# A change to a kernel

A Trainium2 kernel in Tile. Each change is traced through the code before it is run; then its result is given, and at the end why.

## The inputs

From the reference program:

~~~python
D_MODEL = 1024
BATCH = 1
SEQ = 1024
DEPTH = 1
NSA_HEADS = 8
NSA_KV_GROUPS = 2
NSA_HPG = NSA_HEADS // NSA_KV_GROUPS
NSA_HEAD_DIM = 64
N_NSA_BRANCH = 3
CMP_LEN = 32
CMP_STRIDE = 16
CMP_HIDDEN = 128
SLC_LEN = 64
SLC_TOPK = 16
WINDOW = 512
Q_BLOCK = 128
FORCE_SCORE = 1.0e4
GLA_HEADS = 4
GLA_DK = 64
GLA_DV = 128
GLA_GATE_RANK = 16
GLA_GATE_TAU = 16.0
GLA_CHUNK = 64
ROPE_THETA = 500000.0
ROPE_DIM = NSA_HEAD_DIM // 4
D_FF = (8 * D_MODEL + 3 * 256 - 1) // (3 * 256) * 256
EPS = 1e-6
NEG_INF = -1e30
NSA_Q_COLS = NSA_HEADS * NSA_HEAD_DIM
NSA_KV_COLS = N_NSA_BRANCH * 2 * NSA_KV_GROUPS * NSA_HEAD_DIM
NSA_GATE_COLS = NSA_HEADS * N_NSA_BRANCH
GLA_QK_COLS = GLA_HEADS * GLA_DK
GLA_V_COLS = GLA_HEADS * GLA_DV
MERGE_COLS = 2 * D_MODEL
IN_COLS = NSA_Q_COLS + NSA_KV_COLS + NSA_GATE_COLS + 2 * GLA_QK_COLS + 2 * GLA_V_COLS + GLA_GATE_RANK + MERGE_COLS
kernel_name = 'hybrid_nsa_gla_gated_merge_block'
_drawn_inputs = setup_inputs
def setup_inputs(seed: int = 0) -> dict:
    key = jax.random.key(seed)
    ks = jax.random.split(key, 20)
    L = DEPTH
    def nrm(k, shape, scale):
        return jax.random.normal(k, shape, jnp.float32) * scale
    flat_blk = CMP_LEN * NSA_HEAD_DIM
    return {
        'x': nrm(ks[0], (BATCH, SEQ, D_MODEL), 1.0),
        'norm_mix': 1.0 + nrm(ks[1], (L, D_MODEL), 0.02),
        'w_in': nrm(ks[2], (L, D_MODEL, IN_COLS), D_MODEL ** -0.5),
        'cmp_pe_k': nrm(ks[3], (L, CMP_LEN, NSA_HEAD_DIM), 0.1),
        'cmp_pe_v': nrm(ks[4], (L, CMP_LEN, NSA_HEAD_DIM), 0.1),
        'cmp_k_w1': nrm(ks[5], (L, flat_blk, CMP_HIDDEN), flat_blk ** -0.5),
        'cmp_k_w2': nrm(ks[6], (L, CMP_HIDDEN, NSA_HEAD_DIM), CMP_HIDDEN ** -0.5),
        'cmp_v_w1': nrm(ks[7], (L, flat_blk, CMP_HIDDEN), flat_blk ** -0.5),
        'cmp_v_w2': nrm(ks[8], (L, CMP_HIDDEN, NSA_HEAD_DIM), CMP_HIDDEN ** -0.5),
        'gla_gate_w2': nrm(ks[9], (L, GLA_GATE_RANK, GLA_QK_COLS), GLA_GATE_RANK ** -0.5),
        'gla_gate_b': nrm(ks[10], (L, GLA_QK_COLS), 0.1),
        'gla_norm': 1.0 + nrm(ks[11], (L, GLA_DV), 0.02),
        'w_up_nsa': nrm(ks[12], (L, NSA_Q_COLS, D_MODEL), NSA_Q_COLS ** -0.5),
        'w_up_gla': nrm(ks[13], (L, GLA_V_COLS, D_MODEL), GLA_V_COLS ** -0.5),
        'w_out': nrm(ks[14], (L, D_MODEL, D_MODEL), D_MODEL ** -0.5),
        'norm_ffn': 1.0 + nrm(ks[15], (L, D_MODEL), 0.02),
        'w_ffn_gate': nrm(ks[16], (L, D_MODEL, D_FF), D_MODEL ** -0.5),
        'w_ffn_up': nrm(ks[17], (L, D_MODEL, D_FF), D_MODEL ** -0.5),
        'w_ffn_down': nrm(ks[18], (L, D_FF, D_MODEL), D_FF ** -0.5),
        'norm_final': 1.0 + nrm(ks[19], (D_MODEL,), 0.02),
    }
def setup_inputs(seed=0):
    import zlib
    import numpy as np
    out = dict(_drawn_inputs(seed))
    spreads = {}
    factors = {'norm_mix': 3.578,
     'cmp_pe_k': 8.0,
     'cmp_pe_v': 20.92,
     'gla_gate_b': 3.536,
     'gla_norm': 7.603,
     'norm_ffn': 11.771,
     'norm_final': 8.021}
    for name, (base, spread) in spreads.items():
        noise = np.random.default_rng([zlib.crc32(name.encode()), seed]).standard_normal(out[name].shape)
        drawn = base * np.exp(spread * noise) if base else spread * noise
        out[name] = jnp.asarray(drawn.astype(out[name].dtype))
    for name, factor in factors.items():
        out[name] = (out[name] * factor).astype(out[name].dtype)
    return out
~~~

## The kernel

This version passes the check below. Parts that the changes do not touch are left out, as marked.

~~~python
from collections import deque
from contextlib import ExitStack
import numpy as np
import concourse.bass as bass
import concourse.tile as tile
from concourse import mybir
from concourse._compat import with_exitstack
F32 = mybir.dt.float32
F32R = mybir.dt.float32r
BF = mybir.dt.bfloat16
U8 = mybir.dt.uint8
AF = mybir.ActivationFunctionType
OP = mybir.AluOpType
# ... lines 14 to 24 left out
NP, MH = NF // 2, NM // 2
# ... lines 26 to 65 left out
class Fill:
# ... lines 67 to 78 left out
    def cost(self):
        return sum(c for c, _ in self.q)
# ... lines 81 to 90 left out
class Plan:
    def __init__(self, brs, fill, unit):
        self.fill, self.unit = fill, unit
        self.t, self.free = 0.0, dict(A=0.0, D=0.0, P=0.0)
# ... lines 95 to 99 left out
        self.prep = deque()
        self.known = {}
        seen = None
        for b in brs:
            if (b.g, b.i) != seen:
                seen = (b.g, b.i)
                self.prep.append((*seen, len(self.scores)))
            for fn, n in b.scores():
                self.scores.append((b, fn, n))
            b.ready = None
            ts = b.turns()
            for k, (fn, n) in enumerate(ts):
                self.turns.append((b, fn, n, k == len(ts) - 1))
        n = len(self.scores)
        self.prep = deque((g, i, n - k) for g, i, k in self.prep)
# ... lines 115 to 117 left out
    def prepare(self):
        u = self.prep.popleft()[:2]
        self.unit(*u)
        t = self.on("D", self.t, 600.0)
        t = self.on("P", t, 2300.0)
        t = self.on("A", t + COPIED, 600.0)
        self.known[u] = self.on("P", t, 1300.0)
    def score_at(self):
# ... lines 126 to 129 left out
        if self.prep and len(self.scores) <= self.prep[0][2] + PREP:
# ... lines 131 to 135 left out
    def score(self):
# ... lines 137 to 149 left out
        self.s.append((u if b.br else t) + LAT)
# ... lines 151 to 162 left out
    def turn(self):
# ... lines 164 to 169 left out
        self.tb.append(t + LAT)
        self.tb.sort()
        self.pend.append((t + LAT, later, n, b, last))
        if last and b.br:
            self.p += [self.t + LAT] * (1 if b.nkb <= PAIR else 2)
    def value_at(self):
        if not self.pend:
            return None
        t, _, _, b, _ = self.pend[0]
        return max(t, self.o) if b.br == 0 and b.j == 0 else t
    def value(self):
        _, later, n, b, last = self.pend.popleft()
# ... lines 182 to 185 left out
    def run(self):
        ops = dict(T=(self.turn_at, self.turn), S=(self.score_at, self.score), P=(self.value_at, self.value))
# ... lines 188 to 206 left out
def layer_kernel(ctx, tc, a, outT):
    nc = tc.nc
    V, S, P, PE, SP = nc.vector, nc.scalar, nc.gpsimd, nc.tensor, nc.sync
# ... lines 210 to 213 left out
    wpool = tc.alloc_tile_pool(name="wp", bufs=1)
# ... lines 215 to 241 left out
    def big(nm, dt=F32, shape=(1024,)):
        return sb.tile([128, *shape], dt, name=nm, tag="c", bufs=NBIG)
    def prob(nm, dt=F32, shape=(1024,)):
        return sb.tile([128, *shape], dt, name=nm, tag="p", bufs=4)
    def row(nm, dt=F32, shape=(1024,)):
        return rows.tile([128, *shape], dt, name=nm, tag="h", bufs=2 * NK)
    def mid(nm, dt=F32, shape=(512,)):
        return cur["pool"].tile([128, *shape], dt, name=nm, tag=cur["tag"], bufs=cur["bufs"])
    def small(nm, dt=F32, shape=(256,)):
        return sb.tile([128, *shape], dt, name=nm, tag="e", bufs=NSMALL)
    def tiny(nm, n, bufs=2):
        return sb.tile([128, n], F32, name=nm, bufs=bufs)
    def f(ap):
        return ap.bitcast(F32)
# ... lines 256 to 272 left out
    def load_consts():
# ... lines 274 to 279 left out
        P.memset(f(w2b), 0.0)
        for o in (0, 32):
            V.tensor_copy(w2b[o:o + 17, :], t[0:17, :])
        V.tensor_tensor(w2b[64:81, :], t[0:17, :], f(w2b[0:17, :]), OP.subtract)
# ... lines 284 to 290 left out
    def part(src, wh, wl, eng=None, wf=None, dma=SP.dma_start):
        n = src.shape[1]
        wf = (wpool.tile([128, 512], F32, name="wf", bufs=3) if wf is None else wf)[:, :n]
        dma(wf, src)
        S.activation(wh, wf, AF.Copy)
        (eng or V).tensor_tensor(wl, wf, f(wh), OP.subtract)
    def raw_half(src, o, dma=SP.dma_start):
        n = min(4, src.shape[1] - o)
        wf = wpool.tile([128, 512], F32, name="wf", bufs=3)[:, :128 * n]
        dma(wf, src[:, o:o + n, :].rearrange("p a b -> p (a b)"))
        return wf, n
    def half_parts(wf, n):
        wh = wpool.tile([128, 4, 128], F32R, name="wh", bufs=3)
        wl = wpool.tile([128, 4, 128], F32R, name="wl", bufs=3)
        th, tl = [t[:, :n, :].rearrange("p a b -> p (a b)") for t in (wh, wl)]
        S.activation(th, wf, AF.Copy)
        P.tensor_tensor(tl, wf, f(th), OP.subtract)
        return wh, wl
    def half_weights(src, o, dma=SP.dma_start):
        return half_parts(*raw_half(src, o, dma))
    def three(ps, wh, wl, xh, xl, first, last):
        PE.matmul(ps, wh, xh, start=first, stop=False)
        PE.matmul(ps, wh, xl, start=False, stop=False)
        PE.matmul(ps, wl, xh, start=False, stop=last)
    def dense(jobs, two=True, per=1, ready=None):
        w, out = dict(ready or {}), []
        todo = deque((n, o) for n, job in enumerate(jobs) for o in range(0, job[0].shape[1], 4) if (n, o) not in w)
        raw = deque()
        def fetch():
            if todo:
                n, o = todo.popleft()
                raw.append(((n, o), raw_half(jobs[n][0], o)))
# ... lines 323 to 329 left out
        def at(n):
            def getw(k):
                wh, wl = w[n, k // 4 * 4]
                return wh[:, k % 4, :], wl[:, k % 4, :]
            return getw
        out += [(0.0, load if i >= len(w) else lambda: None) for i in range(3)]
        for n in range(len(jobs)):
# ... lines 337 to 342 left out
            out.append((0.0, load))
        return out
    def products(getw, bank, xh, xl, w0, evac, fine=False):
        st, out, n = {}, [], len(xh)
        def at(k, i):
            if k + i == 0:
                st["p"] = bank()
            wh, wl = getw(w0 + k)
            w, x = ((wh, xh[k]), (wh, xl[k]), (wl, xh[k]))[i]
# ... lines 352 to 355 left out
        for k in range(n):
            if fine:
                out += [(216.0, lambda k=k, i=i: at(k, i)) for i in range(3)]
            else:
                out.append((648.0, lambda k=k: [at(k, i) for i in range(3)][2]))
# ... lines 361 to 370 left out
        S.activation(q, q, AF.Exp, scale=-0.5)
        V.tensor_mul(v, v, q)
        V.tensor_mul(v, v, q)
        V.scalar_tensor_tensor(r, v, 1.5, q, op0=OP.add, op1=OP.mult)
    def diagonals(r):
        n, part, out = r.shape[1], r, []
        for i in range(2):
# ... lines 378 to 382 left out
            out.append(dg.rearrange("p a b -> p (a b)"))
# ... lines 384 to 390 left out
    def log_exp():
        tc.keep_in_program_order(S.preload_act_table_set("natural_log_exp_and_others"))
# ... lines 393 to 395 left out
    def log_sigmoid(out, z, before=None):
# ... lines 397 to 399 left out
        S.activation(out, out, AF.Exp, scale=-1.0)
        S.activation(out, out, AF.Ln, bias=1.0)
        V.scalar_tensor_tensor(out, z, 0.0, out, op0=OP.min, op1=OP.subtract)
# ... lines 403 to 417 left out
    def load(dst, src, fn=None):
        tc.keep_in_program_order(fn() if fn else SP.dma_start(dst, src))
    for k in range(NK):
# ... lines 421 to 424 left out
        wh, wl = wh2[:, k % 2, :384], wl2[:, k % 2, :384]
        with tc.high_priority():
# ... lines 427 to 429 left out
            for hf in range(2):
                x, hi = xf[:, hs(hf)], th[:, hs(hf)]
                S.activation(hi, x, AF.Copy, scale=gains[:, 0, k:k + 1])
                if hf == 0 and k:
                    S.activation(wh, wf, AF.Copy)
                elif hf == 0:
                    V.tensor_copy(wh, wf)
                V.scalar_tensor_tensor(tl[:, hs(hf)], x, gains[:, 0, k:k + 1], f(hi), op0=OP.mult, op1=OP.subtract)
                if hf == 0:
                    if k < 2:
                        V.tensor_tensor(wl, wf, f(wh), OP.subtract)
                    else:
                        tc.keep_in_program_order(P.tensor_tensor(wl, wf, f(wh), OP.subtract))
            if 1 < k < NK - 2:
                tc.keep_in_program_order(P.tensor_add(ssq, ssq, sqs))
        w0.append((wh, wl))
# ... lines 446 to 451 left out
        hh.append(th)
        hl.append(tl)
# ... lines 454 to 467 left out
    for k in range(NK):
        wh, wl = w0[k]
        for hf in range(2):
            if k + hf == 0:
                for i, (w, x) in enumerate(((wh, hhf), (wh, hlf), (wl, hhf))):
# ... lines 473 to 475 left out
            for m in range(3):
                three(acc[2 * m + hf], wh[:, bs(m)], wl[:, bs(m)], hhf[hf][k], hlf[hf][k], k == 0, k == NK - 1)
    for n in range(2):
        S.activation(dst[n], acc[n], AF.Copy)
    for hf in range(2):
        tc.keep_in_program_order(S.activation(ssh[:, hs(hf)], ssq[:, hs(hf)], AF.Copy))
        V.tensor_tensor(ssl[:, hs(hf)], ssq[:, hs(hf)], f(ssh[:, hs(hf)]), OP.subtract)
# ... lines 483 to 503 left out
    P.memset(kc, 0.0)
    vc = [[mcst.tile([128, 128], F32R, name=f"vc{g}{o}") for o in range(2)] for g in range(NG)]
    def compress_job(kv):
        d = {}
        def fetch():
            d["w1"] = [big("w1", shape=(8, 128)) for _ in range(2)]
# ... lines 510 to 514 left out
        fetches.append(fetch)
# ... lines 516 to 529 left out
        def hidden():
# ... lines 531 to 537 left out
            P.memset(hd, 0.0)
# ... lines 539 to 543 left out
        def second():
# ... lines 545 to 554 left out
            for g in range(NG):
                src = ps[0:64, 64 * g:64 * (g + 1)]
                for o, v in enumerate(vc[g]):
                    r = slice(64 * o, 64 * o + 64)
                    tc.keep_in_program_order(V.tensor_scalar(v, ident, 0.0, None, op0=OP.mult))
                    S.activation(v[r, 0:64], src, AF.Copy)
                    V.tensor_tensor(v[r, 64:128], src, f(v[r, 0:64]), OP.subtract)
# ... lines 562 to 566 left out
    def key_job(br):
        def evac(p, hf):
# ... lines 569 to 579 left out
            for g in range(NG):
                r, o = slice(64 * g, 64 * g + 64), slice(64 - 64 * g, 128 - 64 * g)
                k = ks[br][g]
                S.activation(k[r, hs(hf)], kt[r, :], AF.Copy)
                V.tensor_tensor(k[o, hs(hf)], kt[r, :], f(k[r, hs(hf)]), OP.subtract)
        return a["w_t"][6 + br], proj(evac)
    def token_weights(src, ncol, per):
        parts, t = [], {}
        def load(k):
# ... lines 589 to 591 left out
            wh, wl = [w[:, o:o + ncol] for w in t["w"]]
            part(src[:, k, :], wh, wl, wf=mid("wt") if ncol > NA else None)
            parts.append((wh, wl))
        return [(0.0, lambda k=k: [load(k), load(k + 1)]) for k in range(0, NK, 2)], parts
    def token_proj(parts, ncol, evac, after={}):
        for b in range(NB):
            ps = ps_t()[:, :ncol]
            for k, (wh, wl) in enumerate(parts):
                PE.matmul(ps, hh[k][:, bs(b)], wh, start=k == 0, stop=False)
                PE.matmul(ps, hh[k][:, bs(b)], wl, start=False, stop=False)
                PE.matmul(ps, hl[k][:, bs(b)], wh, start=False, stop=k == NK - 1)
            evac(ps, b, rtok[:, b:b + 1])
            for fn in after.get(b, []):
# ... lines 605 to 616 left out
    def evac_a(ps, b, rt):
# ... lines 618 to 621 left out
        S.activation(hi, src, AF.Copy, scale=rt)
        V.scalar_tensor_tensor(lo, src, rt, f(hi), op0=OP.mult, op1=OP.subtract)
    vgd = dr.tile([NB, 128, 512], F32, name="vgd")
    def evac_b(ps, b, rt):
        t = mid("vt")
        S.activation(t, ps, AF.Copy, scale=rt)
# ... lines 628 to 631 left out
    lrT = [small("lrT", F32R) for _ in range(4)]
    for t in lrT:
        for o in range(3):
            P.memset(f(t[32 * o:32 * o + 32, :]), float(o != 1))
    def turn_rank(p):
# ... lines 637 to 639 left out
        for o in (0, 64):
            S.activation(lrT[p][o:o + 16, :], ps[0:16, :256], AF.Copy)
        V.tensor_tensor(lrT[p][32:48, :], ps[0:16, :256], f(lrT[p][0:16, :]), OP.subtract)
    def decay(p):
# ... lines 644 to 648 left out
        S.activation(z, ps, AF.Copy)
        log_sigmoid(lsg[p].rearrange("p a b -> p (a b)"), z)
    st = [[mcst.tile([128, 256], F32, name=f"st{i}{j}") for j in range(2)] for i in range(2)]
    for i in range(2):
        for j in range(2):
            P.memset(st[i][j], 0.0)
# ... lines 655 to 658 left out
    for t in QZ:
        P.memset(t, 0.0)
    def gla_prep(c):
# ... lines 662 to 668 left out
        S.activation(cum.rearrange("p a b -> p (a b)"), ps[:, :256], AF.Copy)
# ... lines 670 to 672 left out
        xq = d["xq"] = [prob("xq", shape=(4, 2, 128)) for _ in range(2)]
        qz = QZ[c % 2]
        for o in range(2):
            r = slice(64 * o, 64 * o + 64)
            tc.keep_in_program_order(S.activation(qz[r, o], d["q"][r], AF.Copy))
        def lv(t, h):
            return t.rearrange("p a (n t) -> p a n t", t=2 * h)
        for g, n in ((0, 4), (1, NLV - 4)):
            for i in range(4 * g, 4 * g + n):
                h = LEVELS[i]
                v = lv(cum, h)
                P.tensor_tensor(lv(xx[g][:, i - 4 * g], h), v,
                                v[:, :, :, h - 1:h].to_broadcast([128, 2, 64 // h, 2 * h]), OP.subtract)
            S.activation(xx[g][:, :n], xx[g][:, :n], AF.Abs)
            S.activation(xx[g][:, :n], xx[g][:, :n], AF.Exp, scale=-1.0)
            for i in range(4 * g, 4 * g + n):
# ... lines 689 to 694 left out
                P.tensor_tensor(x[:, :, :, :h], x[:, :, :, :h], lv(d["k"], h)[:, :, :, :h], OP.mult)
# ... lines 696 to 724 left out
    def gla_out(c):
# ... lines 726 to 733 left out
        S.activation(ot.rearrange("p h t -> p (h t)"), po, AF.Copy)
# ... lines 735 to 737 left out
    def gla_turn(c):
# ... lines 739 to 743 left out
        turned["i"] = S.activation(kt.rearrange("p a b -> p (a b)"), ps[:, :256], AF.Copy)
# ... lines 745 to 755 left out
    after = {2: [lambda: turn_rank(0)], 3: [lambda: decay(0)], 4: [lambda: turn_rank(1)],
             5: [lambda: decay(1), lambda: gla_prep(0)]}
    token_proj(wa, NA, evac_a, after)
    gate = gz
    S.activation(gate, gz, AF.Exp, scale=-1.0)
    V.tensor_scalar(gate, gate, 1.0, None, op0=OP.add)
# ... lines 762 to 805 left out
    qr.append([big(f"qr1{h}", shape=(2, 512)) for h in range(2)])
    TZ, gated_in = {}, set()
    def r_job(h):
        def evac(p, hf):
# ... lines 810 to 813 left out
            P.tensor_tensor(t, t, e, OP.mult)
            gated_in.add((h, hf))
        return a["w_t"][12 + h], proj(evac)
    def squares(h, hf):
# ... lines 818 to 822 left out
        S.activation(qh, sq, AF.Copy)
        P.tensor_tensor(ql, sq, f(qh), OP.subtract)
# ... lines 825 to 828 left out
    for n, (h, hf) in enumerate(pieces):
        if n + 1 < len(pieces):
            ahead.append(squares(*pieces[n + 1]))
# ... lines 832 to 839 left out
        S.activation(nq, ps, AF.Ln, scale=-1.0, bias=eps)
        S.activation(nq, nq, AF.Exp, scale=-0.5)
        S.activation(nv, nq, AF.Square, scale=float(np.sqrt(0.5)))
        V.scalar_tensor_tensor(nv, ps, EPS, nv, op0=OP.subtract, op1=OP.mult)
        V.scalar_tensor_tensor(nq, nv, 1.5, nq, op0=OP.add, op1=OP.mult)
        t = tz[:, 0, :]
        V.scalar_tensor_tensor(t, t, ggain, nq, op0=OP.mult, op1=OP.mult)
# ... lines 847 to 851 left out
    for t, o, n in zip(QZ, (CMS, CMW), (512, 320)):
        t = t.rearrange("p a b c -> p (a b c)")[:, :n]
        SP.dma_start(t, a["consts"][:, o:o + n])
        masks.append(t.bitcast(BF))
# ... lines 856 to 865 left out
    rps, order_rp = deque(), deque(i for _, i in units)
    def unit(g, i):
        d = UN[g, i] = {}
        qt = d["q"] = qr[g][i // 4][:, :, bs(i % 4)]
        while len(rps) < 2 and order_rp:
            k = order_rp.popleft()
            rps.append(small("rp", shape=(2, 128)))
# ... lines 873 to 877 left out
        P.tensor_mul(qa, qt, rp[:, 0:1, :].to_broadcast([128, 2, 128]))
        P.tensor_mul(qb, qb, rp[:, 1:2, :].to_broadcast([128, 2, 128]))
        P.tensor_add(qa, qa, qb)
# ... lines 881 to 887 left out
        S.activation(both[:, :, 0], qq, AF.Copy)
        P.tensor_tensor(both[:, :, 1], qq, f(both[:, :, 0]), OP.subtract)
        d["gt"] = gate[:, i, 12 * g:12 * g + 12].rearrange("p (h b) -> p b h", b=3)
    class Branch:
# ... lines 892 to 934 left out
        def weigh(self, pars, ps, z):
# ... lines 936 to 938 left out
            for i, par in reversed(list(enumerate(pars))):
                p, ri, gi = ps[i], r[:, i:i + 1], UN[self.g, self.i]["gt"][:, self.br, h + i:h + i + 1]
                self.p[par] = p
                if par:
                    V.tensor_mul(ri, ri, gi)
                    S.activation(p, p, AF.Copy, scale=ri)
# ... lines 945 to 974 left out
        def turned(self, pt, c):
            th, tl = mid("pth", F32R), mid("ptl", F32R)
            S.activation(th[:, :c], pt[:, :c], AF.Copy)
            V.tensor_tensor(tl[:, :c], pt[:, :c], f(th[:, :c]), OP.subtract)
# ... lines 979 to 1009 left out
        def finish(self):
# ... lines 1011 to 1016 left out
            S.activation(fo[0:64, :], po[64:128, :], AF.Copy)
            if not end:
                t = mid("fp")
                tc.keep_in_program_order(V.tensor_copy(t[0:64, :], po[0:64, :]))
                po = t
            for par in range(2):
                (V if end else P).tensor_tensor(
# ... lines 1024 to 1030 left out
    def up_job(m):
        def make(getw):
            def evac(p, hf):
                t = mid("zt")
                S.activation(t, p, AF.Copy)
# ... lines 1036 to 1044 left out
    def load_ob(hf, hp):
        for h in (2 * hp, 2 * hp + 1):
            if hf == 0:
                obh.append((row if hp else big)("obh", F32R))
                obl.append((row if hp else big)("obl", F32R))
            th, tl, t = obh[h][:, hs(hf)], obl[h][:, hs(hf)], row("obf", shape=(512,)) if hp else mid("obf")
            SP.dma_start(t, ob2[:, h, hs(hf)])
            S.activation(th, t, AF.Copy)
            P.tensor_tensor(tl, t, f(th), OP.subtract)
# ... lines 1054 to 1063 left out
    for g in range(NG):
        for j in range(2):
            th, tl = big("oah", F32R), big("oal", F32R)
            for hf in range(2):
                if g:
                    S.activation(th[:, hs(hf)], oa[g][hf][:, j, :], AF.Copy)
                else:
                    P.tensor_copy(th[:, hs(hf)], oa[g][hf][:, j, :])
                (V if g else P).tensor_tensor(tl[:, hs(hf)], oa[g][hf][:, j, :], f(th[:, hs(hf)]), OP.subtract)
            oah.append(th)
            oal.append(tl)
# ... lines 1075 to 1085 left out
    for _ in range(2):
# ... lines 1087 to 1090 left out
    mg = [[None] * NK for _ in range(2)]
    merged = []
    def let_merged(m):
        if merged:
            za, hf = merged.pop()
            t = mg[hf][m] = row("mg", F32R, (2, 512))
            tc.keep_in_program_order(S.activation(t[:, 0, :], za, AF.Copy))
            V.tensor_tensor(t[:, 1, :], za, f(t[:, 0, :]), OP.subtract)
    def merge_job(m):
        def make(getw):
            out, ps = [], {}
            for hf in range(2):
                def keep_ps(p, hf=hf):
                    ps[hf] = p
                def evac(p, hf=hf):
# ... lines 1106 to 1108 left out
                    tc.keep_in_program_order(S.activation(zz, zz, AF.Sigmoid))
                    let_merged(m - (hf == 0))
                    if m in UP:
                        P.tensor_tensor(zb, u[:, hs(hf)], zb, OP.mult)
# ... lines 1113 to 1116 left out
                    merged.append((za, hf))
# ... lines 1118 to 1129 left out
    fa = tc.alloc_tile_pool(name="fa", bufs=1, reuse_waits="tile")
    cur.update(pool=fa, tag="t", bufs=23)
    x1d = [[dr.tile([128, 512], F32, name="x1d") for _ in range(NM)] for _ in range(2)]
# ... lines 1133 to 1138 left out
    def out_job(hf, m):
        def make(getw):
            def evac(p):
# ... lines 1142 to 1145 left out
                def squares():
                    tc.keep_in_program_order(S.activation(sq, xv, AF.Square))
# ... lines 1148 to 1152 left out
                last.append(squares)
# ... lines 1154 to 1159 left out
    def split(src, th, tl, eng):
        S.activation(th, src, AF.Copy)
        eng.tensor_tensor(tl, src, f(th), OP.subtract)
    def two_parts(t):
        h, l = mid("sqh", F32R), mid("sql", F32R)
        tc.keep_in_program_order(S.activation(h, t, AF.Copy))
        tc.keep_in_program_order(P.tensor_tensor(l, t, f(h), OP.subtract))
# ... lines 1167 to 1174 left out
    los = []
    def flush_los():
        while los:
            tc.keep_in_program_order(los.pop(0)())
    def block(nm, j, t, eng=V, m=None):
        b = XB[nm, j] = (fa if nm in HOME else rows).tile(
            [128, 2, 512], F32R, name="xt", **(HOME[nm] if nm in HOME else dict(tag="h", bufs=2 * NK)))
        th, tl = b[:, 0, :], b[:, 1, :]
        if m is None:
            tc.keep_in_program_order(S.activation(th, t, AF.Copy))
            los.append(lambda: eng.tensor_tensor(tl, t, f(th), OP.subtract))
        else:
            tc.keep_in_program_order(S.activation(th, t, AF.Copy, scale=gain(m)))
            los.append(lambda: V.scalar_tensor_tensor(tl, t, gain(m), f(th), op0=OP.mult, op1=OP.subtract))
# ... lines 1189 to 1191 left out
    def t1_sum(j):
        t = XN[0, j]
        tc.keep_in_program_order(V.tensor_sub(t, XN[1, j], t))
        tc.keep_in_program_order(S.activation(t, t, AF.Copy, scale=gain(j)))
    def scaled_row(j):
        tc.keep_in_program_order(S.activation(XN[1, j], XN[1, j], AF.Copy, scale=gain(j)))
    def t23_sums(j):
        x = XN[1, MH + j]
        for t in (XN[0, j], XN[1, j]):
            tc.keep_in_program_order(V.scalar_tensor_tensor(t, x, gain(MH + j), t, op0=OP.mult, op1=OP.subtract))
    def t4_sum(j):
        t = XN[0, MH + j]
        tc.keep_in_program_order(
            V.scalar_tensor_tensor(t, t, gain(MH + j), XN[0, j], op0=OP.mult, op1=OP.subtract))
# ... lines 1206 to 1213 left out
    minusr = fa.tile([128, 128], F32R, name="minusr", tag="minusr", bufs=1)
# ... lines 1215 to 1219 left out
        S.activation(q, st, AF.Ln, scale=-1.0 / D, bias=eps)
        S.activation(q, q, AF.Exp, scale=-0.5)
        S.activation(v, q, AF.Square, scale=float(np.sqrt(0.5 / D)))
        half_sums[hf] = st, v, q
    def root_end(hf):
        st, v, q = half_sums.pop(hf)
        V.scalar_tensor_tensor(v, st, D * EPS, v, op0=OP.subtract, op1=OP.mult)
        V.scalar_tensor_tensor(rbc[:, hs(hf)], v, 1.5, q, op0=OP.add, op1=OP.mult)
    class Pair:
# ... lines 1229 to 1231 left out
        def loads(self):
            self.raw = {}
            def one(i, o):
                t = self.raw[f"{i + 1}{o + 1}"] = fa.tile([128, 512], F32, name="wr", tag="wr", bufs=NWR)
# ... lines 1236 to 1240 left out
        def sums(self, nm):
            r = self.raw
            if nm not in r:
                x, y = dict(S1=("21", "22"), S2=("S1", "11"), S3=("11", "21"), S4=("12", "S2"))[nm]
                x, y = self.sums(x), self.sums(y)
                t = r[nm] = fa.tile([128, 512], F32, name="ws", tag="ws", bufs=4)
                V.tensor_tensor(t, x, y, OP.add if nm == "S1" else OP.subtract)
            return r[nm]
        def prep(self, step, eng=P):
            t = self.sums(step[0])
            wh = wpool.tile([128, 512], F32R, name="wh", bufs=3)
            wl = wpool.tile([128, 512], F32R, name="wl", bufs=3)
            split(t, wh, wl, eng)
            self.w = dict(self.w, **{step[0]: (wh, wl)})
        def product(self, nm, x, bank, first, after):
            wh, wl = self.w.pop(nm)
            if first:
                self.ps[bank] = ps_m()
            for k in range(MH):
                xh, xl = XB[x, k][:, 0, :], XB[x, k][:, 1, :]
                ps, c = self.ps[bank], slice(128 * k, 128 * k + 128)
                PE.matmul(ps, wh[:, c], xh, start=first and k == 0, stop=False, skip_group_check=not first)
                PE.matmul(ps, wh[:, c], xl, start=False, stop=False, skip_group_check=not first)
                PE.matmul(ps, wl[:, c], xh, start=False, stop=k == MH - 1, skip_group_check=not first)
        def copy(self, nm, bank):
            t = self.s[nm] = mid("sc")
            S.activation(t, self.ps[bank], AF.Copy)
            let_go()
        def after(self, what):
            s, ps = self.s, self.ps
            if what == "21":
                let_go()
            if what.startswith("copy"):
                self.copy(what[4], what[5])
            if what == "11":
                V.tensor_add(s["1"], ps.pop("B"), s["1"])
                self.done(self.p, "11", s.pop("1"), None)
            elif what == "copy3A":
                P.tensor_tensor(s["3"], s["3"], s.pop("5"), OP.add)
                self.done(self.p, "22", s.pop("3"), None)
            elif what == "12":
                V.tensor_add(s["2"], ps.pop("C"), s["2"])
                self.done(self.p, "12", s.pop("2"), None)
            elif what == "21":
                self.done(self.p, "21", None, ps.pop("A"))
    SEVEN = (("11", "11", "A", True, "copy1A"), ("12", "21", "B", True, "11"), ("S2", "T2", "A", False, "copy2A"),
             ("S1", "T1", "C", True, "copy5C"), ("S3", "T3", "A", False, "copy3A"), ("S4", "22", "C", False, "12"),
             ("22", "T4", "A", False, "21"))
    actd = [[dr.tile([128, 512], F32, name="actd") for _ in range(7)] for _ in range(NP)]
    G, US2 = {}, {}
    def columns(blk):
        return rbc[:, hs(int(blk[1]) - 1)]
    def gated(p, blk, t, ps):
        if t is None:
            t = mid("g")
            V.tensor_mul(t, ps, columns(blk))
        else:
            V.tensor_mul(t, t, columns(blk))
        G[p, blk] = t
        held.append((t, columns(blk)))
    held, busy = deque(), [True]
    def let_go():
        while held:
            t, c = held.popleft()
            tc.keep_in_program_order(S.activation(t, t, AF.Silu))
            tc.keep_in_program_order((V if busy else P).tensor_tensor(t, t, c, OP.mult))
    def raised(p, blk, t, ps):
        let_go()
        g = G.pop((p, blk))
        if t is None:
            t = g
        V.tensor_mul(t, g, t if ps is None else ps)
        U = US2.setdefault(p, {})
        U[blk] = t
        d, dma = actd[p], (S if p == NP - 1 else SP).dma_start
        if blk in ("11", "21", "22"):
            dma(d[dict([("11", 0), ("21", 1), ("22", 5)])[blk]], t)
        if "11" in U and "12" in U:
            t1 = U["T1"] = mid("t1")
            V.tensor_sub(t1, U["12"], U.pop("11"))
            dma(d[3], t1)
        if "22" in U and "T1" in U and "T2" not in U:
            t2 = U["T2"] = mid("t2")
            V.tensor_sub(t2, U["22"], U["T1"])
            dma(d[2], t2)
        if "22" in U and "12" in U:
            t3 = U.pop("12")
            P.tensor_tensor(t3, U.pop("22"), t3, OP.subtract)
            dma(d[4], t3)
        if "21" in U and "T2" in U:
            t4 = mid("t4")
            P.tensor_tensor(t4, U.pop("21"), U["T2"], OP.subtract)
            dma(d[6], t4)
            US2.pop(p)
    pairs = []
    for p in range(NP):
        pairs += [Pair(a["w_gate"], p, gated), Pair(a["w_upf"], p, raised)]
    EARLY, VA, VB, OC = 3, 3, 18, 20
    todo = [(q, s) for q in pairs[:EARLY] for s in SEVEN[:2]]
    todo += [(q, s) for q in pairs[:EARLY] for s in SEVEN[2:]] + [(q, s) for q in pairs[EARLY:] for s in SEVEN]
    loads = deque(pairs)
    def first_loads():
        out = []
        for _ in range(EARLY):
            out.append(loads.popleft().loads())
        return [fns[i] for n in (0, 2) for fns in out for i in (n, n + 1)]
    def placed(work, at):
        for i, cost, fn in sorted(at, key=lambda x: -x[0]):
            work.insert(i, (cost, fn))
        return work
    JOB = 11
    def job(m, o, fn, *args, cost=0.0):
        return 3 + JOB * m + o, cost, lambda: fn(*args)
    work = dense([out_job(0, m) for m in range(NM)], False)
    firsts = deque(first_loads())
    at = [job(m, o, load, None, None, firsts.popleft()) for m in range(2, NM) for o in (3, 8)]
    at += [job(m + 1, 8, first_block, m) for m in range(NM - 1)] + [job(m, 2, flush_los) for m in range(2, NM)]
    fill.add(placed(work, at))
    fill.flush()
    work = dense([out_job(1, m) for m in range(NM)], False)
    at = [job(m, o, flush_los) for m in range(NM) for o in (1, 7)]
    at += [job(0, 2, first_block, NM - 1), job(0, 10, sum_parts, 0), job(1, 6, root, 0, cost=450.0), job(2, 5, root_end, 0)]
    for j in range(MH):
        at += [job(1 + j, 2, t1_sum, j), job(1 + j, 8, last_block, "T1", j), job(2 + j, 2, scaled_row, j)]
    for j in range(MH - 1):
        at += [job(MH + 1 + j, 2, t23_sums, j), job(MH + 1 + j, 8, last_block, "T2", j)]
    at += [job(MH + 2 + j, 6, last_block, "T3", j) for j in range(2)]
    fill.add(placed(work, at))
    fill.flush()
    MAKE = [[] for _ in range(26)]
    for i, fn, *n in ((0, t23_sums, 3), (1, last_block, "T2", 3), (2, t4_sum, 0),
                      (3, last_block, "T3", 2), (3, last_block, "T3", 3), (3, t4_sum, 1), (4, last_block, "22", 0), (4, t4_sum, 2), (4, last_block, "22", 1),
                      (5, last_block, "22", 2), (5, last_block, "22", 3), (5, t4_sum, 3),
                      (6, last_block, "T4", 0), (6, last_block, "T4", 1), (7, last_block, "T4", 2), (7, last_block, "T4", 3),
                      (0, sum_parts, 1), (2, root, 1), (4, root_end, 1)):
        MAKE[i].append((fn, *n))
    def prepare(i):
        if i < len(todo):
# ... lines 1379 to 1385 stand in the diff
    order = ExitStack()
    for i, (q, s) in enumerate(todo):
        if i == 0:
            order.enter_context(tc.manual_schedule(engines={mybir.EngineType.DVE}))
        if i == OC:
# ... lines 1391 to 1401 stand in the diff
    fb = tc.alloc_tile_pool(name="fb", bufs=1, side="right", reuse_waits="tile")
    x1, wd, split_w = {}, {}, {}
    begun_sums = {}
    def first_sum(c):
        st = begun_sums[0, c.start] = ps_m()[:, :c.stop - c.start]
        PE.matmul(st, minus, sums[0][0][:, c], start=True, stop=False)
    minus = fa.tile([128, 128], F32, name="minus", tag="minus", bufs=1)
    V.tensor_scalar(minus, ones, -1.0, None, op0=OP.mult)
    sums = [[], []]
    H = [slice(0, 320), slice(320, 512)]
    def plus(blk, mp, ps, c=slice(0, 512)):
        xv = x1[blk, mp][:, c]
        V.tensor_add(xv, xv, ps[:, c])
    def square(blk, mp, n, add=True, c=slice(0, 512)):
        sq = mid("sq")
        S.activation(sq[:, c], x1[blk, mp][:, c], AF.Square)
        if add and sums[n]:
            V.tensor_add(sums[n][0], sums[n][0], sq)
        else:
            sums[n].append(sq)
    def store(blk, mp, hf, c=slice(0, 512), late=False):
        m = mp + (MH if blk[0] == "2" else 0)
        xv, at = x1[blk, mp][:, c], slice(512 * hf + c.start, 512 * hf + c.stop)
        ins = V.scalar_tensor_tensor(xv, xv, gains[:, 2, m:m + 1], rbc[:, at], op0=OP.mult, op1=OP.mult)
        if late:
            tc.keep_in_program_order(ins)
        (S if c.start and mp % 2 else SP).dma_start(outT[:, m, at], xv)
    room = fb.tile([128, 512], F32, name="wd", tag="wd21", bufs=NP)
    def load_wd(nm, p):
        if (nm, p) not in wd:
            t = wd[nm, p] = room if (nm, p) == ("21", 0) else fb.tile([128, 512], F32, name="wd", tag="wd" + nm, bufs=NP)
            SP.dma_start(t, a["w_down"][p][int(nm[1]) - 1][int(nm[0]) - 1])
        return wd[nm, p]
    def load_x1(blk, mp):
        t = x1[blk, mp] = mid("x1")
        m, hf = mp + (MH if blk[0] == "2" else 0), int(blk[1]) - 1
        SP.dma_start(t, x1d[hf][m])
    def weight(n, p):
        if n == 0 and p < 3:
            t = fa.tile([128, 512], F32, name="wr", tag="wr", bufs=NWR)
            SP.dma_start(t, a["w_down"][p][0][0])
            return t
        w = {nm: load_wd(nm, p) for nm in (("11",), ("21", "22"))[n]} if n < 2 else {}
        if n in (1, 4):
            w12 = fa.tile([128, 512], F32, name="wr", tag="wr", bufs=NWR)
            SP.dma_start(w12, a["w_down"][p][1][0])
        if n == 1:
            V.tensor_add(w["21"], w["21"], w["22"])
            return w12
        if n == 2:
            s2 = load_wd("11", p)
            V.tensor_sub(s2, wd["21", p], s2)
        if n == 4:
            s3 = wd.pop(("21", p))
            V.tensor_sub(wd["11", p], w12, wd["11", p])
            return s3
        return w["11"] if n == 0 else wd[{2: "11", 3: "21", 5: "11", 6: "22"}[n], p]
    def s3_for(p):
        t = wd["21", p] = fb.tile([128, 512], F32, name="wd", tag="wd21", bufs=NP)
        V.tensor_sub(t, wd["22", p], wd["11", p])
    def both_halves(p, eng):
        wh, wl = split_w[p] = [fb.tile([128, 512], F32R, name="wd", tag="wd" + nm, bufs=NP) for nm in ("21", "11")]
        split(weight(6, p), wh, wl, eng)
    kept = {}
    def operands(n, p, h=None):
        if h == 1:
            return *split_w[p], *[t[:, H[1]] for t in kept[p]]
        ar = fa.tile([128, 512], F32, name="ar", tag="wr", bufs=NWR)
        SP.dma_start(ar, actd[p][n])
        nm, tag, bufs = ("xk", "xT3", MH) if h == 0 and p < ALL + MH else ("xb", "xb", 8)
        x = fa.tile([128, 2, 512], F32R, name=nm, tag=tag, bufs=bufs)
        xh, xl = x[:, 0, :], x[:, 1, :]
        if h is None:
            wh = wpool.tile([128, 512], F32R, name="wh", bufs=3)
            wl = wpool.tile([128, 512], F32R, name="wl", bufs=3)
            split(weight(n, p), wh, wl, P)
        else:
            if p not in split_w:
                both_halves(p, P)
            wh, wl = split_w[p]
            kept[p] = xh, xl
        split(ar, xh, xl, V)
        return (wh, wl, xh, xl) if h is None else (wh, wl, xh[:, H[0]], xl[:, H[0]])
    def second_parts():
        t = sums[1][0]
        h, l = [fa.tile([128, 512], F32R, name="sqh", tag="ws", bufs=4) for _ in range(2)]
        S.activation(h, t, AF.Copy)
        P.tensor_tensor(l, t, f(h), OP.subtract)
        sums[1][:] = [h, l]
    def roots(n, c=slice(0, 512)):
# ... lines 1492 to 1494 left out
        for i, t in list(enumerate(sums[n]))[begun:]:
            PE.matmul(st, minusr if n else minus, t[:, c], start=i == 0, stop=i == len(sums[n]) - 1)
        v, q = [fa.tile([128, 512], F32, name="nv", tag="ws", bufs=4)[:, :w] for _ in range(2)]
        S.activation(q, st, AF.Ln, scale=-1.0 / D, bias=eps)
        S.activation(q, q, AF.Exp, scale=-0.5)
        S.activation(v, q, AF.Square, scale=float(np.sqrt(0.5 / D)))
        V.scalar_tensor_tensor(v, st, D * EPS, v, op0=OP.subtract, op1=OP.mult)
        V.scalar_tensor_tensor(rbc[:, 512 * n + c.start:512 * n + c.stop], v, 1.5, q, op0=OP.add, op1=OP.mult)
    ALL = 4
    BANK = "ABABABA"
    OUT = ("11", "11", "12", "22", "22", "12", "21")
    todo = [(n, p) for n in range(7) for p in range(NP if n < 6 else ALL)]
    todo += [(6, p, h) for h in range(2) for p in range(ALL, NP)]
    ready, ps = deque(), {}
    at = {}
    def when(i, fn, *args):
        at.setdefault(i, []).append(lambda: fn(*args))
# ... lines 1512 to 1519 left out
    def finish_half(i, h):
# ... lines 1521 to 1524 left out
        when(i + 2, sums[0].__delitem__, slice(1, None))
# ... lines 1526 to 1528 left out
    with tc.manual_schedule(engines={mybir.EngineType.SP}):
        for i in range(3):
            ready.append(operands(*todo[i]))
        asked = 3
        q.after(s[4])
        psum("pp4", m=8)
        log_exp()
        for i, (n, p, *h) in enumerate(todo):
            if p == 0:
                if n in (0, 1, 3):
                    ps[BANK[n]] = [ps_m() for _ in range(MH)]
# ... lines 1540 to 1542 left out
            for _ in range(2 if n == 6 and p in (2, 3) and not h else 1):
                if asked < len(todo):
                    ready.append(operands(*todo[asked]))
# ... lines 1546 to 1548 left out
            wh, wl, xh, xl = ready.popleft()
# ... lines 1550 to 1558 left out
            for mp in range(MH):
# ... lines 1560 to 1564 left out
                PE.matmul(dst, wl[:, c], xh, start=False, stop=p == NP - 1, skip_group_check=not first)
# ... lines 1566 to 1577 left out
    fa.release()
    fb.release()
    wpool.release()
# ... lines 1581 to 1625 left out
~~~

## The check

Each version is built for the chip and then run in the instruction-level simulator with its race detector on. The run must end, and the outputs must be finite and agree with the reference within bounds. A version can fail by a data race, a semaphore race, a deadlock, NaN or inf, wrong values, a read of memory that it has not written, or a refusal by the build. The simulator fills memory that was never written with NaN and refuses most reads of bytes that still belong to an earlier tile. Tile gives a tile its slot at its first write; tiles of one tag take their slots in the order in which the code first writes them, while other ready work may be reordered; a deadlock over slots is found when the kernel is built.

## Change 1, to the kernel above

~~~diff
--- before.py
+++ after.py
@@ -1379,7 +1379,13 @@
             q, s = todo[i]
             if loads and (i in (2 * EARLY + 5, 2 * EARLY + 10) or s is SEVEN[0] and i > 2 * EARLY):
                 loads.popleft().load()
-            q.prep(s, V if VA <= i < VB else P)
+            if not busy:
+                return q.prep(s, P)
+            x = q.sums(s[0])
+            wh, wl = [wpool.tile([128, 512], F32R, name=nm, bufs=3) for nm in ("wh", "wl")]
+            tc.keep_in_program_order(S.activation(wh, x, AF.Copy))
+            los.append(lambda: (V if VA <= i < VB else P).tensor_tensor(wl, x, f(wh), OP.subtract))
+            q.w[s[0]] = wh, wl
     ahead = deque(range(len(todo)))
     for _ in range(3):
         prepare(ahead.popleft())
@@ -1391,11 +1397,13 @@
             order.close()
             busy.clear()
         q.product(*s)
+        if i < len(todo) - 1:
+            q.after(s[4])
+        flush_los()
         if ahead:
             prepare(ahead.popleft())
-        flush_los()
-        if i < len(todo) - 1:
-            q.after(s[4])
+        if busy and i + 4 < len(todo):
+            todo[i + 4][0].sums(todo[i + 4][1][0])
         for fn, *n in MAKE[i] if i < len(MAKE) else ():
             fn(*n)
     rows.release()
~~~

### Trace

1. Hunk by hunk.
 - Hunk 1, in `prepare`: while `busy` holds, `q.prep(s, ...)` is replaced by inline code. It allocates `wh` and `wl` from `wpool` (bufs=3 each, [128, 512] F32R) and issues the ACT copy into `wh` at once. The subtract that fills `wl` becomes a lambda appended to `los`, and the pair goes into `q.w[s[0]]`. With `busy` empty the old `q.prep(s, P)` is kept.
 - Hunk 2, in the product loop: `q.after(s[4])` and `flush_los()` move ahead of `prepare(...)`. While busy, the sums for `todo[i + 4]` are made early (tag "ws", bufs=4).

2. Operand legality. `S.activation(wh, x, AF.Copy)` reads and writes SBUF. The subtract reads `x` and `f(wh)` and writes `wl`, all SBUF, on VectorE or GpSimd. GpSimd touches no PSUM here. These are the operations `split` performs, so legality closes.

3. Does the lambda bind the wrong names? `i`, `x`, `wh` and `wl` are locals of one `prepare` call, so each lambda keeps its own set. `V if VA <= i < VB else P` uses the index being prepared. Closed.
 The assignment `q.w[s[0]] = wh, wl` mutates the dict in place, where `prep` rebuilt it. Whether `self.w` belongs to the instance is in lines 1229 to 1231, which are left out, so nothing is concluded from it.

4. Who writes `wl` before each product reads it? Start at the first trip. `busy = [True]` is non-empty, and `busy.clear()` comes only at i = 20 (`OC`). So the three calls in `for _ in range(3): prepare(ahead.popleft())` all take the new branch.
 - prepare(0): `wh0` is written, and the lambda for `wl0` goes into `los`.
 - prepare(1): likewise for `wl1`.
 - prepare(2): likewise for `wl2`.
 After these calls no `wl` subtract has been issued; three lambdas wait.

5. Does anything flush between that loop and the first product? The lines that follow are printed in full: `order = ExitStack()`, the `for`, the `if i == 0` with `tc.manual_schedule`, the `if i == OC` with its two lines, then `q.product(*s)`. There is no `flush_los()`. The earlier `job(..., flush_los)` entries belong to `fill`, and `fill.flush()` runs before `prepare` is even defined. They cannot drain entries appended later.

6. Trip i = 0. `q.product("11", "11", "A", True, "copy1A")` pops `(wh0, wl0)` and for each k issues `PE.matmul(ps, wl[:, c], xh, ...)`. In the program `wl0` has had no writer. Then `q.after("copy1A")` runs, and only then `flush_los()` issues the subtracts for `wl0`, `wl1` and `wl2`.
 Could Tile put the subtract ahead of the matmul? Its dependencies come from access history in code order, so a write traced after a read follows that read. The later write cannot feed the product. `wl0` also gets its slot at its first write, which has not occurred when it is read. The third matmul of k = 0 therefore reads a tile that was never written: NaN fill or bytes of an earlier `wl` user. This holds on every schedule.

7. Later trips. At i = 0 prepare(3) follows the flush, so the `wl3` lambda waits in `los`. It is flushed at i = 1, and product 3 comes at i = 3. A middle trip: prepare(13) is called at i = 10 and flushed at i = 11, ahead of product 13. At the end of the busy span, prepare(22) at i = 19 is flushed at i = 20, ahead of product 22. From i = 20 on `q.prep(s, P)` writes both parts at once. Products 1 and 2 are served by the flush at i = 0. Only product 0 is starved.

8. Do the early sums deadlock on "ws" or lack their raw data? `todo` is 0 to 5 for "11"/"12" of three pairs, then five steps per pair from 6. At i = 2 `todo[6]` makes S1 and S2; i = 4 makes S3; i = 5 makes S4, which fills the four slots. At i = 7 `todo[11]` needs two slots again. S1's copy came with prepare(7) at i = 4 and its subtract with the flush at i = 5; S2's last reader is the S4 sum at i = 5. Those readers stand earlier in the code, so no cycle shows.
 At i = 17 `todo[21]` opens pair 3. Its `load` is called in prepare(11), at i = 8, so the call precedes the use. The largest index reached is `todo[23]`, at i = 19.

9. Does moving `q.after` ahead of `prepare` lose a value? `q.after` uses `ps`, `s` and `let_go`, none of which `prepare` writes. It still follows `q.product`. Closed.

10. Weighing. The early sums and the reordered loop body show no fault in the printed lines. The deferral in step 4 does: the first product consumes `wl0` before the only code that writes it. Wrong values or NaN downstream would be consequences; the unwritten read is met first, whatever stage reports it. The forecast is a failure by a read of never-written tile memory in the first gate product.

Verdict before the run: it reads memory that it has not written, or goes out of bounds (chance of passing: 3 in 100).

### Result

The version read memory that it had not written, or went out of bounds.

~~~text
RuntimeError: Attempt to read data for sbuf tensor wl_9971 (id: 1713) accessed memory that's potentially conflicting with
  - wl_9851 (line 304, id: 1694)
~~~

## Trying a fix

Steps 4 to 6 already found this fault: `wl_9971` is the low-part tile that the first product reads before `flush_los()` writes it. The bytes it reads conflict with `wl_9851`, an earlier tile made at line 304 in `half_parts`. One flush after the three opening `prepare` calls supplies the missing writes.

~~~diff
--- before.py
+++ after.py
@@ -1390,4 +1390,5 @@
     for _ in range(3):
         prepare(ahead.popleft())
+    flush_los()
     order = ExitStack()
     for i, (q, s) in enumerate(todo):
~~~

The flush issues the subtracts for products 0, 1 and 2 on GpSimd before any product reads them; later pairs keep a full trip between flush and use. The hidden risk is the four `ws` slots: if the left-out lines of `root` take two of them, the early S3 sum at i = 4 stands before `root_end` on VectorE and deadlocks. That keeps the forecast at a moderate pass. Chance of passing: 66 in 100.

The patched version passed the check.

The run confirms that the printed flush cures the fault; the patched version was not run on a chip. It gives up the deferral of the first three subtracts past product 0, and also issues there any entry that `block` had left in `los`. It keeps the later deferrals, the early sums and the new loop order. The slot deadlock that the forecast feared rested on a guess at the left-out lines of `root`; the build found none. No other printed place needs mending.

## Why change 1 failed

The deciding rule has two parts: a queued lambda writes nothing until it is called, and Tile takes a read before a write when the program traces them in that order. Before the change `q.prep` called `split`, which issued both writes at once.

A chip would be harmed by this order too: the matmuls would multiply by stale weights, with the correct subtract traced after them (not run).

The trace in hindsight. The forecast was right. Step 6 decided it, on the call sequence of steps 4 and 5. The result settles step 6's alternative, "NaN fill or bytes of an earlier `wl` user", for the second.

Step 8 is false in "then five steps per pair from 6": five holds for indices 6 to 20, and from 21 `pairs[EARLY:]` gives seven each. Its later numbers do not depend on that.

Recounted and sound: the last busy trip is 19, it prepares 22 and makes the early sum for `todo[23]`; prepare(11) falls at i = 8. Step 3 left the owner of `self.w` open, on omitted lines. Step 8's slot question is settled: a deadlock over slots is found when the kernel is built, and the failing version already got past the build. The patched version keeps the early sums where they were and passes.

To carry over. When a tile's write is moved into a queued closure, find the call that drains the queue and check that it precedes the first reader, including for the items prepared before the loop starts.
